# A change to a kernel

A Trainium2 kernel in raw Bass. Each change is traced through the code before it is run; then its result is given, and at the end why.

## The inputs

From the reference program:

~~~python
D_MODEL = 1024
BATCH = 1
SEQ = 256
DEPTH = 2
CHUNK = 64
Q_BLOCK = 128
HEAD_DIM = 64
ROPE_DIM = HEAD_DIM // 4
ROPE_THETA = 500000.0
RMS_EPS = 1e-6
A_HEADS = D_MODEL // (2 * HEAD_DIM)
A_WIDTH = A_HEADS * HEAD_DIM
B_HEADS = D_MODEL // (4 * HEAD_DIM)
B_QK_WIDTH = B_HEADS * 2 * HEAD_DIM
B_VDIM = 2 * HEAD_DIM
B_WIDTH = B_HEADS * B_VDIM
C_WIDTH = D_MODEL // 2
CONV_W = 3
D_HEADS = D_MODEL // (2 * HEAD_DIM)
D_WIDTH = D_HEADS * HEAD_DIM
D_LEFT_CHUNKS = 8
D_BAND = (D_LEFT_CHUNKS + 1) * CHUNK
REL_CLIP = 128
X_HEADS = 4
X_HEAD_DIM = D_MODEL // X_HEADS
N_MEM = 256
D_FF = 2816
N_EVEN = (DEPTH + 1) // 2
N_ODD = DEPTH // 2
EVEN_SIZES = (A_WIDTH, A_WIDTH, A_WIDTH, A_HEADS, B_QK_WIDTH, B_QK_WIDTH, B_WIDTH)
ODD_SIZES = (C_WIDTH, C_WIDTH, C_WIDTH, D_WIDTH, D_WIDTH, D_WIDTH)
EVEN_IN = 3 * A_WIDTH + A_HEADS + 2 * B_QK_WIDTH + B_WIDTH
ODD_IN = 3 * C_WIDTH + 3 * D_WIDTH
EVEN_MIX = A_WIDTH + B_WIDTH
ODD_MIX = C_WIDTH + D_WIDTH
RET_HEADS = 4
def setup_inputs(seed=0):
    out = dict(first_inputs(seed))
    for name, value in second_inputs(seed + 1).items():
        if name != "x":
            out[name + "_2"] = value
    return out
def setup_inputs(seed=0):
    import zlib
    import numpy as np
    out = dict(_drawn_inputs(seed))
    spreads = {}
    factors = {'odd_qk_gains': 8.0,
     'x_qk_gains': 4.244,
     'gla_b_a_2': 17.194,
     'ffn_post_norm_2': 2.785,
     'ffn_pre_norm_2': 3.062,
     'gla_w_a2_2': 2.703,
     'mix_norm_2': 2.764}
    for name, (base, spread) in spreads.items():
        noise = np.random.default_rng([zlib.crc32(name.encode()), seed]).standard_normal(out[name].shape)
        drawn = base * np.exp(spread * noise) if base else spread * noise
        out[name] = jnp.asarray(drawn.astype(out[name].dtype))
    for name, factor in factors.items():
        out[name] = (out[name] * factor).astype(out[name].dtype)
    return out
~~~

## The kernel

This version passes the check below. Parts that the changes do not touch are left out, as marked.

~~~python
from collections import namedtuple
from contextlib import ExitStack
import numpy as np
import concourse.bass as bass
from concourse import mybir
F32 = mybir.dt.float32
F32R = mybir.dt.float32r
I32 = mybir.dt.int32
ALU = mybir.AluOpType
ACT = mybir.ActivationFunctionType
AX = mybir.AxisListType
P = 128
T = 256
D = 1024
KB = D // P
FF = 2816
HB = FF // P
CW = 256
EPS = 1e-6
MEM_NORMS = 2
LAMBDA_INIT = 0.8 - 0.6 * float(np.exp(-0.0))
GATE, UP, OTHER = range(3)
RING = 4
BANKS = 4
# ... lines 25 to 27 left out
    def __init__(self):
        self.split = self.evac = self.chain = 0
        self.sums = None
class Counts:
    def __init__(self):
        self.norm = 0
        self.gen = 0
        self.fill = 0
        self.head = 0
        self.rot = 0
        self.att = 0
        self.pv = 0
        self.group = 0
        self.conv = 0
        self.mean = 0
        self.meanb = 0
Unit = namedtuple("Unit", "raw half k0 nk first last out mode src need slot free held")
VALUES = ("av", "bv", "dv", "rv", "ev", "gv")
Linear = namedtuple("Linear", "u0 u1 o0 o1")
def gain_columns():
    at, n = {}, 0
    for name, width in ([(f"ln{l}{j}", 8) for l in range(2) for j in range(5)]
                        + [("pre0", 8), ("pre1", 8), ("mix0", 8), ("mix1", 8), ("post0", 8), ("post1", 8), ("final", 8)]
                        + [("even", 4), ("odd", 2), ("subln", 1), ("x0", 4), ("x1", 4), ("conv", 12),
                           ("ba", 4), ("fb", 1)]):
        at[name] = n
        n += width
    return at, n
def plan_stream(io):
    loads, units, outs, lin = [], [], [], {}
    slot, holder = 0, [None] * RING
    def add(name, chunks, rows, mode, src, need, frees=lambda c: OTHER, width=CW):
# ... lines 60 to 78 left out
        lin[name] = Linear(u0, len(units), o0, len(outs))
    def cols(w, c0, n):
        return [(w, c0 + c) for c in range(0, n, CW)]
    gen, fill = 0, 0
    def ffn(f, gu, wo):
        nonlocal gen
        add(f"up{f}", gu, KB, "F", "hn", gen, lambda c: UP if c % 2 else GATE)
        add(f"down{f}", cols(wo, 0, D), HB, "F", "hid", f)
        gen += 1
    def project(w, *parts):
        for name, c0, width in parts:
            add(name, cols(w, c0, width), KB, "T" if name in VALUES else "F", "hn", gen)
    for n in range(2):
        def fused(w):
            return [x for c in range(0, FF, CW) for x in ((w, c), (w, FF + c))]
# ... lines 94 to 116 left out
        def paired(a, b):
            return [x for c in range(0, FF, CW) for x in ((a, c), (b, c))]
# ... lines 119 to 131 left out
def build(nc, io, out):
    loads, units, outs, lin = plan_stream(io)
    GC, NG = gain_columns()
    freed, count = [], [0, 0, 0]
    for _, kind in outs:
        count[kind] += 1
        freed.append((kind, count[kind]))
    last_of_load = {u.raw: i for i, u in enumerate(units)}
    last_reader = {}
    for i, u in enumerate(units):
        if u.src != "hid":
            last_reader[u.src, u.need] = i
    last_hid_reader = [lin[f"down{f}"].u1 - 1 for f in range(8)]
    with ExitStack() as ctx:
        def sb(name, shape, dt=F32):
            return ctx.enter_context(nc.sbuf_tensor(name, shape, dt))
        def sem(name):
            return ctx.enter_context(nc.semaphore(name))
        x = sb("x", [P, KB, T])
        hn_hi = sb("hn_hi", [P, KB, T], F32R)
        hn_lo = sb("hn_lo", [P, KB, T], F32R)
        mn_hi = sb("mn_hi", [P, KB, T], F32R)
        mn_lo = sb("mn_lo", [P, KB, T], F32R)
        raw = sb("raw", [P, RING, 8, CW])
        w_hi = sb("w_hi", [P, RING, 8, P], F32R)
        w_lo = sb("w_lo", [P, RING, 8, P], F32R)
        t1 = sb("t1", [P, KB, T])
        t2 = sb("t2", [P, KB, T])
        keep = sb("keep", [P, 16, T])
        prob = sb("prob", [P, 3, 2, T])
        probT = sb("probT", [P, 2, 2, T])
        gains = sb("gains", [P, NG])
        mats = sb("mats", [P, 7, P])
        colc = sb("colc", [P, 4])
        silu_g = sb("silu_g", [P, 2, T])
        hidf = sb("hidf", [P, 2, T])
# ... lines 168 to 171 left out
        with nc.sbuf_tensor("hid_hi", [P, HB, T], F32R) as hid_hi, nc.sbuf_tensor("hid_lo", [P, HB, T], F32R) as hid_lo:
            pass
        work = sb("work", [P, 2 * HB, T])
        ident, ones, ones64, perm_rope, perm_ret = (mats[:, i, :] for i in range(5))
        reverse = mats[:, 6, :]
        key_before = mats[:, 5, 0:64]
        eps_col, rope_freq = colc[:, 0:1], colc[:, 1:2]
        acc = ctx.enter_context(nc.psum_tensor("acc", [P, BANKS, 512], F32))
        wide = ctx.enter_context(nc.psum_tensor("wide", [P, 4, 512], F32))
        raw_in = [sem(f"raw_in{i}") for i in range(RING)]
        w_hi_ready, w_lo_ready, unit_done = sem("w_hi_ready"), sem("w_lo_ready"), sem("unit_done")
        gate_evac, out_evac = sem("gate_evac"), sem("out_evac")
        hn_hi_ready, hn_lo_ready = sem("hn_hi_ready"), sem("hn_lo_ready")
        mn_hi_ready, mn_lo_ready = sem("mn_hi_ready"), sem("mn_lo_ready")
        silu_done, hid_mul, hid_hi_ready, hid_lo_ready = sem("silu_done"), sem("hid_mul"), sem("hid_hi_ready"), sem("hid_lo_ready")
        squares_added = sem("squares_added")
        squares, sums_done, std_done, normed = sem("squares"), sem("sums_done"), sem("std_done"), sem("normed")
        const_in, mats_in, mem_in, x_in = sem("const_in"), sem("mats_in"), sem("mem_in"), sem("x_in")
        dve_chain, act_chain, pool_chain = sem("dve_chain"), sem("act_chain"), sem("pool_chain")
        head_sq, head_sums, head_std, head_normed = sem("head_sq"), sem("head_sums"), sem("head_std"), sem("head_normed")
        rot_done, rot_added = sem("rot_done"), sem("rot_added")
        scores, biased, expd, probs, turned, turned_copied = (
            sem("scores"), sem("biased"), sem("expd"), sem("probs"), sem("turned"), sem("turned_copied"))
        attended, att_out = sem("attended"), sem("att_out")
        masks_in, pos_in, lam_in, wa_in, tables_in = (
            sem("masks_in"), sem("pos_in"), sem("lam_in"), sem("wa_in"), sem("tables_in"))
        gate_step = sem("gate_step")
        rope_step = sem("rope_step")
        lam_step = sem("lam_step")
        conv_done = sem("conv_done")
        ret_s, ret_p, ret_o, ret_copied = sem("ret_s"), sem("ret_p"), sem("ret_o"), sem("ret_copied")
        gla_mm, gla_dve, gla_act = sem("gla_mm"), sem("gla_dve"), sem("gla_act")
        mean_off, mean_sums, mean_act, mean_normed = sem("mean_off"), sem("mean_sums"), sem("mean_act"), sem("mean_normed")
        final_out = sem("final_out")
        band_in, band_turned, band_masked = sem("band_in"), sem("band_turned"), sem("band_masked")
        memk_out = work[:, 0:8, :]
        memv = work[:, 8:16, :].rearrange("p b t -> p (b t)").rearrange("p (i n) -> p i n", i=2)
        cat = keep[:, 0:8, :]
        def vals(a, nb):
            return work[:, a:a + nb, :].rearrange("p b t -> p (b t)").rearrange("p (i n) -> p i n", i=2)
# ... lines 212 to 224 left out
        def band(h):
            return work[:, 8 + 2 * h:10 + 2 * h, :] if h < 4 else keep[:, 8 + 2 * (h - 4):10 + 2 * (h - 4), :]
        cum, ncum = keep[0:8, 14, :], keep[0:8, 15, :]
        def half(a, h):
            return work[64 * (h % 2):64 * (h % 2) + 64, a + h // 2, :]
        def attention(kind):
            def halves(v, b0):
                return [(h, [(v[:, :, 64 * h:64 * h + 64], 0, 64 * (h % 2))], [b0 + h // 2] if h % 2 else []) for h in range(8)]
# ... lines 233 to 248 left out
            def span(*names):
                return [i for name in names for i in range(lin[name].u0, lin[name].u1)]
            def project(*names):
                s.project(span(*names))
            def rms(gain=None):
                s.rms(c.norm, gain is not None and wants_column[c.gen - 1])
                c.norm += 1
            def residual(name, scale, gain):
                s.residual(c, name, scale, None if gain is None else GC[gain])
                c.gen += 1
            def head(src, nb, per, gain, before=(), after=()):
                s.head_norm(c, src, nb, per, gain, before, after)
                c.head += 1
            def att(kind, between=(), final=False):
                items, pvs, scale = attention(kind)
                s.attend(c, items, pvs, scale, between, final)
                c.att += len(items)
                c.pv += len(pvs)
                c.group += sum(1 for _, _, out in pvs if out)
            def mean(nb, per, gate, before=()):
                s.mean_norm(c, nb, per, gate, before)
                c.mean += 1
                c.meanb += nb
            def split_cat(a, b):
                s.cat_split(c, range(a, b))
            def rotate(src, perm, cs, sn, between=()):
                s.rotate(c, src, perm, cs, sn, between)
                c.rot += 4
# ... lines 277 to 349 left out
        def gain_col(g):
            name, i = g if isinstance(g, tuple) else (g, 0)
            return gains[:, GC[name] + i:GC[name] + i + 1]
        def out_ap(o):
            return acc[:, o % BANKS, 0:T]
        def wait_free(eng, o):
            if o >= BANKS:
                kind, n = freed[o - BANKS]
                eng.wait_ge((gate_evac, hid_mul, out_evac)[kind], n)
        name_of = {i: name for name, l in lin.items() for i in range(l.u0, l.u1)}
        def dest_ap(i):
            name, u = name_of[i], units[i]
            n = u.out - lin[name].o0
            if u.mode == "F":
                return work[:, dest[name] + n, :]
            return vals(dest[name], nblk[name])[:, u.half, CW * (n // 2):CW * (n // 2) + CW]
        def next_of(weave, done, step, steps):
            n = len(weave) * (step + 1) // steps
            return n + 1 if n < len(weave) and units[weave[n]].mode == "T" and units[weave[n]].half else n
        wants_column = [any(u.mode == "T" and u.src == "hn" and u.need == g for u in units) for g in range(14)]
        rcol = small[:, 46:48]
        g_q, g_k, g_v = work[:, 16:20, :], work[:, 20:24, :], vals(32, 8)
# ... lines 372 to 376 left out
        nmax = small[:, 16:22].rearrange("p (s q) -> p s q", s=3)
        rsum = small[:, 22:28].rearrange("p (s q) -> p s q", s=3)
        rinv = small[:, 28:34].rearrange("p (s q) -> p s q", s=3)
        rinv_lam = small[:, 34:36]
        lam_sum, lam_exp, neg_lam = small[:, 40:42], small[:, 42:44], small[:, 44:45]
        fills = {"hn": (hn_hi, hn_lo, hn_hi_ready, hn_lo_ready), "mn": (mn_hi, mn_lo, mn_hi_ready, mn_lo_ready)}
        def forget_z(i):
            return t2[0:8, 2 + i, :]
        block = ctx.enter_context(nc.Block())
        @block.sync
        def _(sp):
            sp.dma_start(gains[:, :], io["gains"]).then_inc(const_in, 16)
            sp.dma_start(x[:, :, :], io["x"].rearrange("(k p) t -> p k t", p=P)).then_inc(x_in, 16)
            for r, (src, nk, width) in enumerate(loads):
                if r == 1:
                    sp.dma_start(mats[:, :, :], io["mats"]).then_inc(mats_in, 16)
                    sp.dma_start(colc[:, :], io["cols"]).then_inc(mats_in, 16)
                if r >= RING:
                    sp.wait_ge(w_lo_ready, last_of_load[r - RING] + 1)
                sp.dma_start(raw[:, r % RING, 0:nk, 0:width], src).then_inc(raw_in[r % RING], 16)
            for k in range(0, KB, 2):
                sp.wait_ge(normed, KB * MEM_NORMS + k + 2)
                sp.dma_start(out.rearrange("(k p) t -> p k t", p=P)[:, k:k + 2, :], t1[:, k:k + 2, :]).then_inc(final_out, 16)
            sp.wait_ge(final_out, 16 * KB // 2)
        @block.tensor
        def _(pe):
            s = Stages()
            state = Progress()
            def unit(i):
                u = units[i]
                if u.first:
                    wait_free(pe, u.out)
                pe.wait_ge(w_hi_ready, i + 1)
# ... lines 410 to 413 left out
                else:
                    a_hi, a_lo, r_hi, r_lo = fills[u.src]
                fresh = u.src != "hid" and (i == 0 or (units[i - 1].src, units[i - 1].need) != (u.src, u.need))
                if u.mode == "F":
                    wh, wl = w_hi[:, u.slot], w_lo[:, u.slot]
                    bank = out_ap(u.out)
                    for j in range(u.nk):
                        if fresh:
                            pe.wait_ge(r_hi, 8 * u.need + j + 1)
                            pe.wait_ge(r_lo, 8 * u.need + j + 1)
                        nc.tensor.matmul(bank, wh[:, j, :], a_hi[:, u.k0 + j, :], start=u.first and j == 0, stop=False)
                        nc.tensor.matmul(bank, wh[:, j, :], a_lo[:, u.k0 + j, :], start=False, stop=False)
                    pe.wait_ge(w_lo_ready, i + 1)
                    for j in range(u.nk):
                        mm = nc.tensor.matmul(bank, wl[:, j, :], a_hi[:, u.k0 + j, :], start=False,
                                              stop=u.last and j == u.nk - 1)
                else:
                    if fresh:
# ... lines 432 to 443 left out
                mm.then_inc(unit_done, 1)
                if state.sums is not None and u.src == "hn" and i >= BANKS - 1:
                    sum_squares()
            def take(ids):
                for i in ids:
                    unit(i)
                    if units[i].last:
                        state.evac = freed[units[i].out][1]
            def sum_squares():
                i, column = state.sums
                state.sums = None
                pe.wait_ge(squares_added, 7 * (i + 1))
                mm = nc.tensor.matmul(wide[:, 0, 0:T], ones, t1[:, 0, :], start=True, stop=True)
                if column:
                    for t in range(2):
                        mm = nc.tensor.matmul(wide[:, 1, 2 * t:2 * t + 2], t1[:, 0, P * t:P * t + P], ones[:, 0:2],
                                              start=True, stop=True)
                mm.then_inc(sums_done, 1)
            def setup():
                pe.wait_ge(mats_in, 32)
            def rms(i, column):
                state.sums = (i, column)
            def write_out(gain):
                sum_squares()
            def residual(c, name, scale, gain):
                take(range(lin[name].u0, lin[name].u1))
            def ffn_up(f, n, c, gain):
                l = lin[f"up{f}"]
                for j, i in enumerate(range(l.u0, l.u1)):
                    unit(i)
                    if n is not None and j == 11:
                        pe.wait_ge(squares_added, 7 * (c.norm + 1))
                        nc.tensor.matmul(wide[:, 1, 0:T], ones, t1[:, 0, :], start=True, stop=True).then_inc(sums_done, 1)
# ... lines 477 to 490 left out
            def rotate(c, src, perm, cs, sn, between):
                if c.rot == 0:
                    pe.wait_ge(head_normed, c.head)
                else:
                    pe.wait_ge(out_evac, state.evac)
                if c.mean:
                    pe.wait_ge(mean_act, 6 * c.mean)
                for b in range(4):
                    pe_rot = nc.tensor.matmul(wide[:, b, :], perm, src[:, 2 * b:2 * b + 2, :].rearrange("p b t -> p (b t)"),
                                              start=True, stop=True)
                    pe_rot.then_inc(rot_done, 1)
                take(between)
            def attend(c, items, pvs, scale, between, final):
# ... lines 504 to 513 left out
                group, fresh, taken = c.group, True, 0
                for i in range(len(items) + 3):
                    if i < len(items):
                        q, k, bias, gate, _ = items[i]
# ... lines 518 to 558 left out
            def band_bias(c):
                pe.wait_ge(band_in, 16 * 9)
                pe.wait_ge(head_std, c.head)
                for h in range(8):
                    if h >= 4:
                        pe.wait_ge(band_masked, h - 3)
                    nc.tensor.matmul(wide[:, h % 4, :], reverse, band(h).rearrange("p q k -> p (q k)"), start=True, stop=True)\
                        .then_inc(band_turned, 1)
                pe.wait_ge(band_masked, 8)
            def retention(between):
                pe.wait_ge(rot_added, 8)
                pe.wait_ge(out_evac, state.evac)
                v, taken = vals(36, 4), 0
                for h in range(5):
# ... lines 573 to 605 left out
            def gla_gates(between):
                pe.wait_ge(wa_in, 16)
                pe.wait_ge(out_evac, freed[lin["gq"].o0][1])
                for h in range(4):
                    mm = nc.tensor.matmul(wide[:, h, 0:T], wa2[96:128, P * h:P * h + P], t2[96:128, 6, :], start=True, stop=True)
                mm.then_inc(gla_mm, 1)
                take(between)
# ... lines 613 to 626 left out
            def gla_outputs(between):
                pe.wait_ge(out_evac, state.evac)
                pe.wait_ge(gla_act, 7)
                pe.wait_ge(gla_dve, 5)
# ... lines 631 to 657 left out
            s.head_norm, s.rotate, s.attend = head_norm, rotate, attend
            s.retention, s.mean_norm = retention, mean_norm
            s.gla_gates, s.gla_scores, s.gla_outputs = gla_gates, gla_scores, gla_outputs
            order(s)
        @block.scalar
        def _(act):
            s = Stages()
            state = Progress()
            def link(ins):
                state.chain += 1
                ins.then_inc(act_chain, 1)
                act.wait_ge(act_chain, state.chain)
            def split_after(i):
                while state.split < len(units) and (units[state.split].free or 0) <= i + 1:
                    n, u = state.split, units[state.split]
                    act.wait_ge(raw_in[u.raw % RING], 16 * (u.raw // RING + 1))
                    if u.free is not None:
                        act.wait_ge(unit_done, u.free)
                    nc.scalar.activation(w_hi[:, u.slot, 0:u.nk, :], raw[:, u.raw % RING, 0:u.nk, P * u.half:P * u.half + P],
                                         ACT.Copy).then_inc(w_hi_ready, 1)
                    state.split = n + 1
            def take(ids):
                for i in ids:
                    if units[i].last:
                        state.evac = freed[units[i].out][1]
                    split_after(i)
            def logs():
                nc.scalar.preload_act_table_set("natural_log_exp_and_others")
            def rsqrt(out, mean_scale, sums, between):
                link(nc.scalar.activation(between, sums, ACT.Ln, scale=mean_scale, bias=eps_col))
                return nc.scalar.activation(out, between, ACT.Exp, scale=-0.5)
            def setup():
                act.wait_ge(const_in, 16)
                act.wait_ge(x_in, 16)
            def high(k, gain):
                nc.scalar.activation(hn_hi[:, k, :], x[:, k, :], ACT.Copy, scale=gains[:, gain + k:gain + k + 1])\
                    .then_inc(hn_hi_ready, 1)
            def square(k):
                nc.scalar.activation(t1[:, k, :], x[:, k, :], ACT.Square).then_inc(squares, 1)
            def first_fill(gain):
                for k in range(8):
                    high(k, gain)
                split_after(-1)
                for k in range(8):
                    square(k)
                act.wait_ge(mats_in, 32)
                act.wait_ge(lam_step, 1)
                nc.scalar.activation(lam_exp, lam_sum, ACT.Exp).then_inc(lam_step, 1)
                act.wait_ge(rope_step, 1)
                nc.scalar.activation(rope_s, hidf[:, 0:1, :], ACT.Sin).then_inc(rope_step, 1)
                nc.scalar.activation(hidf[:, 1:2, :], hidf[:, 0:1, :], ACT.Sin, scale=0.5).then_inc(rope_step, 1)
            def rms(i, column):
                logs()
                act.wait_ge(sums_done, i + 1)
                if column:
                    rsqrt(rcol, 1.0 / D, wide[:, 1, 0:4:2], small[:, 48:50])
                rsqrt(rstd[:, 0, :], 1.0 / D, wide[:, 0, 0:T], rstd[:, 1, :]).then_inc(std_done, 1)
            def residual(c, name, scale, gain):
# ... lines 716 to 719 left out
                for n in range(l.u0, l.u1):
                    u = units[n]
                    if n < l.u1 - 1:
                        split_after(n)
                    if u.last:
                        act.wait_ge(out_evac, freed[u.out][1])
                        if gain is not None:
                            high(u.out - l.o0, gain)
                        square(u.out - l.o0)
                split_after(l.u1 - 1)
            def ffn_up(f, n, c, gain):
                l = lin[f"up{f}"]
                if f:
                    act.wait_ge(unit_done, last_hid_reader[f - 1] + 1)
                for ch in range(FF // CW):
                    u0, m0 = l.u0 + 4 * ch, HB * f + 2 * ch
                    for h in range(2):
                        split_after(u0 + h)
                        act.wait_ge(gate_evac, m0 + h + 1)
                        nc.scalar.activation(silu_g[:, h, :], silu_g[:, h, :], ACT.Silu).then_inc(silu_done, 1)
                    for h in range(2):
                        split_after(u0 + 2 + h)
                        act.wait_ge(hid_mul, m0 + h + 1)
                        nc.scalar.activation(hid_hi[:, 2 * ch + h, :], hidf[:, h, :], ACT.Copy).then_inc(hid_hi_ready, 1)
                    if n is not None and ch == 1:
                        act.wait_ge(mem_in, 16 * (n + 1))
                        for k in range(8):
                            nc.scalar.activation(t1[:, k, :], keep[:, k, :], ACT.Square).then_inc(squares, 1)
                    if n is not None and ch == 3:
                        act.wait_ge(sums_done, c.norm + 1)
                        rsqrt(t2[:, 0, :], 1.0 / D, wide[:, 1, 0:T], t2[:, 1, :]).then_inc(std_done, 1)
# ... lines 751 to 755 left out
            def cat_split(c, blocks):
                if c.group:
                    act.wait_ge(att_out, c.group)
                act.wait_ge(head_normed, c.head)
                if c.conv:
                    act.wait_ge(conv_done, 4 * c.conv)
                act.wait_ge(unit_done, last_reader["mn", c.fill - 1] + 1)
                for k in blocks:
                    if c.mean:
                        act.wait_ge(mean_normed, c.meanb - len(blocks) + k + 1)
                    cat_split_blocks([k])
            def cat_split_blocks(blocks):
                for k in blocks:
                    nc.scalar.activation(mn_hi[:, k, :], cat[:, k, :], ACT.Copy).then_inc(mn_hi_ready, 1)
            def head_norm(c, src, nb, per, gain, before, after):
                act.wait_ge(out_evac, state.evac)
                act.wait_ge(gate_step, 4)
                if c.group:
# ... lines 774 to 813 left out
            def forget_gates(c):
                logs()
                act.wait_ge(gate_step, 1)
                nc.scalar.activation(forget_z(2), forget_z(1), ACT.Exp, scale=-1.0).then_inc(gate_step, 1)
                act.wait_ge(gate_step, 2)
                nc.scalar.activation(forget_z(2), forget_z(2), ACT.Ln, bias=1.0).then_inc(gate_step, 1)
            def mean_norm(c, nb, per, gate, before):
# ... lines 821 to 824 left out
                if c.mean:
                    take(before)
                act.wait_ge(out_evac, state.evac)
                nc.scalar.activation(gate, gate, ACT.Silu).then_inc(mean_act, 1)
                if not c.mean:
# ... lines 830 to 834 left out
            def rotate(c, src, perm, cs, sn, between):
                take(between)
# ... lines 837 to 854 left out
            def gla_scores(between):
                take(between[0:4])
                act.wait_ge(gla_mm, 2)
                nc.scalar.activation(g_kdecT.rearrange("p (a b) t -> p a (b t)", a=2), wide[:, 0:2, :], ACT.Copy)\
                    .then_inc(gla_act, 1)
                take(between[4:8])
            s.setup, s.rms, s.residual, s.ffn_up, s.project, s.first_fill = setup, rms, residual, ffn_up, take, first_fill
            s.cat_split, s.head_norm, s.attend, s.forget_gates = cat_split, head_norm, attend, forget_gates
            s.mean_norm, s.gla_gates, s.gla_scores, s.rotate = mean_norm, gla_gates, gla_scores, rotate
            s.retention = s.conv = s.gla_outputs = take
            s.band_bias = s.write_out = lambda *a: None
            order(s)
        @block.vector
        def _(dve):
            s = Stages()
            state = Progress()
            def link(ins):
                state.chain += 1
                ins.then_inc(dve_chain, 1)
                dve.wait_ge(dve_chain, state.chain)
            def split_after(i):
                while state.split < len(units) and (units[state.split].free or 0) <= i + 1:
                    n, u = state.split, units[state.split]
                    dve.wait_ge(w_hi_ready, n + 1)
                    if u.free is not None:
                        dve.wait_ge(unit_done, u.free)
                    nc.vector.tensor_tensor(w_lo[:, u.slot, 0:u.nk, :], raw[:, u.raw % RING, 0:u.nk, P * u.half:P * u.half + P],
                                            w_hi[:, u.slot, 0:u.nk, :].bitcast(F32), ALU.subtract).then_inc(w_lo_ready, 1)
                    state.split = n + 1
            def take(ids):
                for i in ids:
                    u, name = units[i], name_of[i]
                    dve.wait_ge(unit_done, i + 1)
                    ps = out_ap(u.out)
# ... lines 889 to 891 left out
                        ins = nc.vector.tensor_tensor(t2[96:128, 6, :], ps[96:128], rstd[96:128, 0, :], ALU.mult)
                    elif u.src == "mn":
                        ins = nc.vector.tensor_copy(dest_ap(i), ps)
                    elif u.mode == "F":
                        ins = nc.vector.tensor_tensor(dest_ap(i), ps, rstd[:, 0, :], ALU.mult)
                    else:
                        ins = nc.vector.tensor_scalar(dest_ap(i), ps, rcol[:, u.half:u.half + 1], None, ALU.mult)
                    ins.then_inc(out_evac, 1)
                    state.evac = freed[u.out][1]
                    split_after(i)
            def setup():
                dve.wait_ge(const_in, 16)
                dve.wait_ge(x_in, 16)
                link(nc.vector.tensor_scalar(gain_col("subln"), gain_col("subln"), 1.0 - LAMBDA_INIT, None, ALU.mult))
            def low(k, gen, gain):
                dve.wait_ge(hn_hi_ready, 8 * gen + k + 1)
                nc.vector.scalar_tensor_tensor(hn_lo[:, k, :], x[:, k, :], gains[:, gain + k:gain + k + 1],
                                               hn_hi[:, k, :].bitcast(F32), ALU.mult, ALU.subtract).then_inc(hn_lo_ready, 1)
            def first_fill(gain):
                for k in range(8):
                    low(k, 0, gain)
                split_after(-1)
                dve.wait_ge(mats_in, 32)
                dve.wait_ge(lam_in, 16)
                lp = prob[:, 0, 0, :].rearrange("p (a b d) -> p a b d", a=2, b=2)
                pr = prob[:, 1, 0, 0:128].rearrange("p (a d) -> p a d", a=2)
                link(nc.vector.tensor_tensor(pr, lp[:, :, 0, :], lp[:, :, 1, :], ALU.mult))
                nc.vector.tensor_reduce(lam_sum, pr, AX.X, ALU.add).then_inc(lam_step, 1)
                dve.wait_ge(pos_in, 16)
                a, n, m = hidf[:, 0, :], hidf[:, 1, :], silu_g[:, 0, :]
                link(nc.vector.tensor_copy(n, pos[:, :]))
                link(nc.vector.tensor_scalar(a, n, rope_freq, None, ALU.mult))
                link(nc.vector.tensor_scalar(n, a, 1.0 / TWO_PI, None, ALU.mult))
                link(nc.vector.tensor_scalar(n, n, ROUND, None, ALU.add))
                link(nc.vector.tensor_scalar(n, n, -ROUND, None, ALU.add))
                for part in TWO_PI_PARTS:
                    link(nc.vector.scalar_tensor_tensor(a, n, -part, a, ALU.mult, ALU.add))
                link(nc.vector.tensor_scalar(m, a, PI, -TWO_PI, ALU.is_gt, ALU.mult))
                link(nc.vector.tensor_tensor(a, a, m, ALU.add))
                link(nc.vector.tensor_scalar(m, a, -PI, TWO_PI, ALU.is_lt, ALU.mult))
                link(nc.vector.tensor_tensor(a, a, m, ALU.add))
                nc.vector.tensor_scalar(a, a, PI, -PI, ALU.min, ALU.max).then_inc(rope_step, 1)
                dve.wait_ge(lam_step, 2)
                link(nc.vector.tensor_tensor(neg_lam, lam_exp[:, 1:2], lam_exp[:, 0:1], ALU.subtract))
                link(nc.vector.tensor_scalar(neg_lam, neg_lam, -LAMBDA_INIT, None, ALU.add))
                dve.wait_ge(rope_step, 3)
                link(nc.vector.tensor_tensor(n, n, n, ALU.mult))
                link(nc.vector.tensor_scalar(rope_c, hidf[:, 1:2, :], -2.0, 1.0, ALU.mult, ALU.add))
            def rms(i, column):
                dve.wait_ge(std_done, i + 1)
            def write_out(gain):
                for k in range(8):
                    nc.vector.scalar_tensor_tensor(t1[:, k, :], x[:, k, :], gains[:, gain + k:gain + k + 1], rstd[:, 0, :],
                                                   ALU.mult, ALU.mult).then_inc(normed, 1)
            def cat_split(c, blocks):
                for k in blocks:
                    dve.wait_ge(mn_hi_ready, 8 * c.fill + k + 1)
                    nc.vector.tensor_tensor(mn_lo[:, k, :], cat[:, k, :], mn_hi[:, k, :].bitcast(F32), ALU.subtract)\
                        .then_inc(mn_lo_ready, 1)
            def residual(c, name, scale, gain):
                l, later = lin[name], []
                for n in range(l.u0, l.u1):
                    u = units[n]
                    if u.last:
                        k = u.out - l.o0
# ... lines 957 to 974 left out
                def scaled(h):
                    dve.wait_ge(unit_done, u0 + h + 1)
                    nc.vector.tensor_tensor(silu_g[:, h, :], out_ap(units[u0 + h].out), rstd[:, 0, :], ALU.mult)\
                        .then_inc(gate_evac, 1)
                def mul(h):
                    dve.wait_ge(unit_done, u0 + 2 + h + 1)
                    dve.wait_ge(silu_done, m0 + h + 1)
                    if m0:
                        dve.wait_ge(hid_hi_ready, m0 - 1 + h)
                        dve.wait_ge(hid_lo_ready, m0 - 1 + h)
                    nc.vector.tensor_tensor(hidf[:, h, :], silu_g[:, h, :], out_ap(units[u0 + 2 + h].out),
                                            ALU.mult).then_inc(hid_mul, 1)
                def low_hid(h):
                    dve.wait_ge(hid_hi_ready, m0 + h + 1)
                    dve.wait_ge(hid_mul, m0 + h + 1)
                    nc.vector.tensor_tensor(hid_lo[:, 2 * ch + h, :], hidf[:, h, :], hid_hi[:, 2 * ch + h, :].bitcast(F32),
                                            ALU.subtract).then_inc(hid_lo_ready, 1)
# ... lines 992 to 1002 left out
                        def mem_low(k):
                            dve.wait_ge(mn_hi_ready, 8 * c.fill + k + 1)
                            nc.vector.tensor_tensor(mn_lo[:, k, :], t1[:, k, :], mn_hi[:, k, :].bitcast(F32), ALU.subtract)\
                                .then_inc(mn_lo_ready, 1)
# ... lines 1007 to 1012 left out
            def head_norm(c, src, nb, per, gain, before, after):
                take(before)
                dve.wait_ge(head_std, c.head + 1)
                if not before:
                    dve.wait_ge(head_sq, c.head + 1)
                for b in range(nb):
                    r = t2[:, b // 2 if per == 256 else b, :]
                    ins = nc.vector.scalar_tensor_tensor(src[:, b, :], src[:, b, :], gain_col(gain[b]), r, ALU.mult, ALU.mult)
                ins.then_inc(head_normed, 1)
                take(after)
            def rotate(c, src, perm, cs, sn, between):
                if c.rot == 0:
                    dve.wait_ge(head_normed, c.head)
                else:
                    dve.wait_ge(tables_in, 16 * 3)
                    dve.wait_ge(out_evac, state.evac)
                for b in range(4):
                    pair = src[:, 2 * b:2 * b + 2, :]
# ... lines 1031 to 1039 left out
            def attend(c, items, pvs, scale, between, final):
# ... lines 1041 to 1046 left out
                for i in range(len(items) + 3):
# ... lines 1048 to 1078 left out
                    if i - 3 in pv_of and pvs[pv_of[i - 3]][2]:
# ... lines 1080 to 1082 left out
                        nc.vector.tensor_copy(cat[:, b[0]:b[-1] + 1, :],
                                              wide[:, 3, 0:T * len(b)].rearrange("p (b t) -> p b t", t=T)).then_inc(att_out, 1)
                        if final:
                            cat_split(c, b)
# ... lines 1087 to 1089 left out
            def forget_gates(c):
                dve.wait_ge(out_evac, state.evac)
                z, a, e, f = (forget_z(i) for i in range(4))
                link(nc.vector.tensor_scalar(z, z, gain_col("fb")[0:8], None, ALU.add))
                link(nc.vector.tensor_scalar(a, z, -1.0, None, ALU.mult))
                nc.vector.tensor_tensor(a, a, z, ALU.max).then_inc(gate_step, 1)
                dve.wait_ge(gate_step, 3)
                link(nc.vector.scalar_tensor_tensor(f, z, 0.0, e, ALU.min, ALU.subtract))
                link(nc.vector.memset(a, 1.0))
                link(nc.vector.tensor_tensor_scan(z, a, f, 0.0, ALU.mult, ALU.add))
                nc.vector.tensor_scalar(cum, z, 8.0, None, ALU.mult)
                nc.vector.tensor_scalar(ncum, z, -8.0, None, ALU.mult).then_inc(gate_step, 1)
            def band_bias(c):
                for h in range(8):
                    dve.wait_ge(band_turned, h + 1)
                    for qt in range(2):
                        ins = nc.vector.tensor_tensor(band(h)[:, qt, :], wide[:, h % 4, T * (1 - qt):T * (1 - qt) + T],
                                                      chunked_odd[:, qt, :], ALU.add)
                    ins.then_inc(band_masked, 1)
            def conv(ids):
                cb, cc, ch, y = work[:, 24:28, :], work[:, 28:32, :], work[:, 32:36, :], t1[:, 0:4, :]
                w = gains[:, GC["conv"]:GC["conv"] + 12]
                dve.wait_ge(out_evac, state.evac)
                for b in range(4):
                    link(nc.vector.tensor_tensor(ch[:, b, :], cc[:, b, :], ch[:, b, :], ALU.mult))
# ... lines 1115 to 1174 left out
            def gla_scores(between):
                dve.wait_ge(out_evac, state.evac)
                dve.wait_ge(gla_act, 6)
                flat = lambda v: v.rearrange("p h t -> p (h t)")
# ... lines 1179 to 1217 left out
        @block.gpsimd
        def _(pool):
            s = Stages()
            def add_squares(i):
                for k in range(1, 8):
                    pool.wait_ge(squares, 8 * i + k + 1)
                    if 7 * i + k > 1:
                        pool.wait_ge(squares_added, 7 * i + k - 1)
                    nc.gpsimd.tensor_tensor(t1[:, 0, :], t1[:, 0, :], t1[:, k, :], ALU.add).then_inc(squares_added, 1)
            def setup():
                pool.dma_start(prob[:, 0, 0, :], io["lam"].partition_broadcast(P)).then_inc(lam_in, 16)
                pool.dma_start(pos[:, :], io["positions"].partition_broadcast(P)).then_inc(pos_in, 16)
                pool.dma_start(keep[:, 0:8, :], io["mem"].rearrange("(k p) t -> p k t", p=P)).then_inc(mem_in, 16)
                pool.dma_start(causal, io["masks"][:, 0:2, :]).then_inc(masks_in, 16)
                pool.dma_start(chunked, io["masks"][:, 2:4, :]).then_inc(masks_in, 16)
                nc.gpsimd.memset(wa2[96:128, :], 0.0).then_inc(pool_chain, 1)
                pool.wait_ge(pool_chain, 1)
                pool.dma_start(wa2[112:128, :], io["wa2"]).then_inc(wa_in, 16)
            def first_fill(gain):
                add_squares(0)
            def ffn_up(f, n, c, gain):
                if f == 1:
                    pool.wait_ge(mn_lo_ready, 8 * c.fill)
                    pool.dma_start(keep[:, 0:8, :], io["mem"].rearrange("(k p) t -> p k t", p=P)).then_inc(mem_in, 16)
                if n is not None:
                    add_squares(c.norm)
            def residual(c, name, scale, gain):
                add_squares(c.norm)
                if name == "down2":
                    pool.wait_ge(unit_done, lin[name].u1)
                    pool.dma_start(chunked_odd, io["masks"][:, 2:4, :]).then_inc(band_in, 16)
                    for h in range(8):
                        b = io["band"]
                        skew = bass.AP(b.tensor, 512 * h, [[1, P], [P, 2], [1, T]])
                        pool.dma_start(band(h), skew).then_inc(band_in, 16)
                if name == "down4":
                    pool.wait_ge(unit_done, lin[name].u1)
                    pool.dma_start(work[:, 0:4, :], io["rotations"]).then_inc(tables_in, 16)
                    pool.dma_start(dil_bias, io["masks"][:, 4:6, :]).then_inc(tables_in, 16)
                    pool.dma_start(keep[:, 8:16, :], io["decay"]).then_inc(tables_in, 16)
            def gla_gates(between):
                nc.gpsimd.memset(carry, 1.0).then_inc(pool_chain, 1)
                pool.wait_ge(pool_chain, 2)
                nc.gpsimd.memset(carry.rearrange("p h t -> p (h t)").rearrange("p (c j) -> p c j", j=64)[:, :, 0:1], 0.0)\
                    .then_inc(pool_chain, 1)
                nc.gpsimd.memset(g_scores, 0.0).then_inc(pool_chain, 1)
            s.setup, s.first_fill, s.ffn_up, s.residual, s.gla_gates = setup, first_fill, ffn_up, residual, gla_gates
            s.rms = s.project = s.head_norm = s.attend = s.mean_norm = s.cat_split = s.rotate = lambda *a: None
            s.forget_gates = s.band_bias = s.conv = s.retention = s.gla_scores = s.gla_outputs = s.write_out = lambda *a: None
            order(s)
PI = float(np.float32(np.pi))
TWO_PI = 2.0 * float(np.pi)
TWO_PI_PARTS = (6.28125, 1014 * 2.0 ** -19, TWO_PI - 6.28125 - 1014 * 2.0 ** -19)
ROUND = 1.5 * 2.0 ** 23
def constants():
    f32 = np.float32
    p = np.arange(P)
    mats = np.zeros((P, 7, P), f32)
    mats[:, 0] = np.eye(P)
    mats[:, 1] = 1.0
    mats[:, 2] = (p[:, None] // 64) == (p[None, :] // 64)
    for m in range(P):
        if m % 64 < 8:
            mats[m + 8, 3, m] = -1.0
        elif m % 64 < 16:
            mats[m - 8, 3, m] = 1.0
# ... lines 1284 to 1287 left out
    cols = np.zeros((P, 4), f32)
# ... lines 1289 to 1309 left out
def lay_out(inputs):
    GC, NG = gain_columns()
    gains = np.zeros((P, NG), np.float32)
    def put(name, v):
        gains[:, GC[name]:GC[name] + v.shape[1]] = v
    def blocks(v):
        return v.reshape(-1, P).T
    def twice(v):
        return np.concatenate([v, v], axis=-1).T
# ... lines 1319 to 1338 left out
_WEIGHTS = ["ffn1_w_in", "ffn1_w_out", "ffn2_w_in", "ffn2_w_out", "even_w_in", "even_w_out", "odd_w_in", "odd_w_out",
            "x_w_q", "x_w_kv", "x_w_o", "ffn_pre_w_gate_2", "ffn_pre_w_up_2", "ffn_pre_w_down_2", "ab_w_in_2",
            "ab_w_out_2", "gla_w_in_2", "gla_w_out_2", "ffn_post_w_gate_2", "ffn_post_w_up_2", "ffn_post_w_down_2"]
def kernel(**inputs):
    import concourse.bacc as _bacc
    from concourse.bass_utils import run_bass_kernel_spmd as _run
    inputs = {k: np.asarray(v) for k, v in inputs.items()}
    arrays = {**lay_out(inputs), **constants(), **{n: inputs[n] for n in _WEIGHTS}}
    arrays = {f"in_{k}": np.ascontiguousarray(v) for k, v in arrays.items()}
    nc = _bacc.Bacc("TRN2", target_bir_lowering=False, num_devices=1)
    io = {k[3:]: nc.dram_tensor(k, a.shape, mybir.dt.from_np(a.dtype), kind="ExternalInput").ap() for k, a in arrays.items()}
    out = nc.dram_tensor("out", (D, T), F32, kind="ExternalOutput").ap()
    build(nc, io, out)
    r = _run(nc, [arrays], core_ids=[0])
    return np.ascontiguousarray(r.results[0]["out"].T)[None]
~~~

## The check

Each version is built for the chip and then run in the instruction-level simulator with its race detector on. The run must end, and the outputs must be finite and agree with the reference within bounds. A version can fail by a data race, a semaphore race, a deadlock, NaN or inf, wrong values, a read of memory that it has not written, or a refusal by the build. The simulator fills memory that was never written with NaN and refuses most reads of bytes that still belong to an earlier tile. The race detector takes semaphore waits and drains, with what follows from them, as order. Queue order serves between TensorE's matmuls and transposes, except in the row-tile case below; on another engine it does not order a compute instruction's write after an earlier compute instruction's read, whatever the distance. It also counts as data races, when nothing orders them, two engines on one PSUM bank and 32-partition quadrant, reads included; two matmuls from different row tiles of one tiling mode into one bank and quadrant; and two Pool instructions in which different Q7 cores both read or both write the same 16 partitions, the cores being counted from each operand's start partition. A wait on an engine's compute instruction covers its earlier compute instructions. Most reads of SBUF or PSUM bytes last written under another tensor's name are refused, padding included.

## Change 1, to the kernel above

~~~diff
--- before.py
+++ after.py
@@ -386,14 +386,16 @@
         @block.sync
         def _(sp):
             sp.dma_start(gains[:, :], io["gains"]).then_inc(const_in, 16)
-            sp.dma_start(x[:, :, :], io["x"].rearrange("(k p) t -> p k t", p=P)).then_inc(x_in, 16)
             for r, (src, nk, width) in enumerate(loads):
-                if r == 1:
-                    sp.dma_start(mats[:, :, :], io["mats"]).then_inc(mats_in, 16)
-                    sp.dma_start(colc[:, :], io["cols"]).then_inc(mats_in, 16)
                 if r >= RING:
                     sp.wait_ge(w_lo_ready, last_of_load[r - RING] + 1)
                 sp.dma_start(raw[:, r % RING, 0:nk, 0:width], src).then_inc(raw_in[r % RING], 16)
+                if r == 0:
+                    for k in range(0, KB, 4):
+                        sp.dma_start(x[:, k:k + 4, :], io["x"].rearrange("(k p) t -> p k t", p=P)[:, k:k + 4, :]).then_inc(x_in, 16)
+                if r == 2:
+                    sp.dma_start(mats[:, :, :], io["mats"]).then_inc(mats_in, 16)
+                    sp.dma_start(colc[:, :], io["cols"]).then_inc(mats_in, 16)
             for k in range(0, KB, 2):
                 sp.wait_ge(normed, KB * MEM_NORMS + k + 2)
                 sp.dma_start(out.rearrange("(k p) t -> p k t", p=P)[:, k:k + 2, :], t1[:, k:k + 2, :]).then_inc(final_out, 16)
@@ -453,6 +455,8 @@
                 i, column = state.sums
                 state.sums = None
                 pe.wait_ge(squares_added, 7 * (i + 1))
+                if i == 0:
+                    pe.wait_ge(mats_in, 32)
                 mm = nc.tensor.matmul(wide[:, 0, 0:T], ones, t1[:, 0, :], start=True, stop=True)
                 if column:
                     for t in range(2):
@@ -460,7 +464,7 @@
                                               start=True, stop=True)
                 mm.then_inc(sums_done, 1)
             def setup():
-                pe.wait_ge(mats_in, 32)
+                pass
             def rms(i, column):
                 state.sums = (i, column)
             def write_out(gain):
@@ -667,8 +671,8 @@
                 state.chain += 1
                 ins.then_inc(act_chain, 1)
                 act.wait_ge(act_chain, state.chain)
-            def split_after(i):
-                while state.split < len(units) and (units[state.split].free or 0) <= i + 1:
+            def split_after(i, stop=len(units)):
+                while state.split < stop and (units[state.split].free or 0) <= i + 1:
                     n, u = state.split, units[state.split]
                     act.wait_ge(raw_in[u.raw % RING], 16 * (u.raw // RING + 1))
                     if u.free is not None:
@@ -688,14 +692,16 @@
                 return nc.scalar.activation(out, between, ACT.Exp, scale=-0.5)
             def setup():
                 act.wait_ge(const_in, 16)
-                act.wait_ge(x_in, 16)
             def high(k, gain):
                 nc.scalar.activation(hn_hi[:, k, :], x[:, k, :], ACT.Copy, scale=gains[:, gain + k:gain + k + 1])\
                     .then_inc(hn_hi_ready, 1)
             def square(k):
                 nc.scalar.activation(t1[:, k, :], x[:, k, :], ACT.Square).then_inc(squares, 1)
             def first_fill(gain):
+                split_after(-1, 2)
                 for k in range(8):
+                    if k % 4 == 0:
+                        act.wait_ge(x_in, 16 * (k // 4 + 1))
                     high(k, gain)
                 split_after(-1)
                 for k in range(8):
@@ -872,8 +878,8 @@
                 state.chain += 1
                 ins.then_inc(dve_chain, 1)
                 dve.wait_ge(dve_chain, state.chain)
-            def split_after(i):
-                while state.split < len(units) and (units[state.split].free or 0) <= i + 1:
+            def split_after(i, stop=len(units)):
+                while state.split < stop and (units[state.split].free or 0) <= i + 1:
                     n, u = state.split, units[state.split]
                     dve.wait_ge(w_hi_ready, n + 1)
                     if u.free is not None:
@@ -901,14 +907,16 @@
                     split_after(i)
             def setup():
                 dve.wait_ge(const_in, 16)
-                dve.wait_ge(x_in, 16)
                 link(nc.vector.tensor_scalar(gain_col("subln"), gain_col("subln"), 1.0 - LAMBDA_INIT, None, ALU.mult))
             def low(k, gen, gain):
                 dve.wait_ge(hn_hi_ready, 8 * gen + k + 1)
                 nc.vector.scalar_tensor_tensor(hn_lo[:, k, :], x[:, k, :], gains[:, gain + k:gain + k + 1],
                                                hn_hi[:, k, :].bitcast(F32), ALU.mult, ALU.subtract).then_inc(hn_lo_ready, 1)
             def first_fill(gain):
+                split_after(-1, 2)
                 for k in range(8):
+                    if k % 4 == 0:
+                        dve.wait_ge(x_in, 16 * (k // 4 + 1))
                     low(k, 0, gain)
                 split_after(-1)
                 dve.wait_ge(mats_in, 32)
@@ -1227,6 +1235,7 @@
             def setup():
                 pool.dma_start(prob[:, 0, 0, :], io["lam"].partition_broadcast(P)).then_inc(lam_in, 16)
                 pool.dma_start(pos[:, :], io["positions"].partition_broadcast(P)).then_inc(pos_in, 16)
+                pool.wait_ge(raw_in[3], 16)
                 pool.dma_start(keep[:, 0:8, :], io["mem"].rearrange("(k p) t -> p k t", p=P)).then_inc(mem_in, 16)
                 pool.dma_start(causal, io["masks"][:, 0:2, :]).then_inc(masks_in, 16)
                 pool.dma_start(chunked, io["masks"][:, 2:4, :]).then_inc(masks_in, 16)
~~~

### Trace

1. The diff, hunk by hunk.
- Sync queue: the single `x` DMA becomes two, blocks 0-3 and 4-7, issued after load 0, each adding 16 to `x_in`. The `mats`/`colc` DMAs move from before load 1 to after load 2.
- PE `sum_squares`: `pe.wait_ge(mats_in, 32)` when `i == 0`; PE `setup` loses that wait.
- ACT `split_after`: new `stop` argument. `setup` loses its `x_in` wait; `first_fill` splits units 0-1 first, then waits `x_in` 16 at k=0 and 32 at k=4.
- DVE: the same three alterations.
- Pool `setup`: `pool.wait_ge(raw_in[3], 16)` before the `mem` DMA.

2. Sync order by hand. The queue holds gains, load 0, x[0:4], x[4:8], load 1, load 2, mats, colc, load 3; then at r=4 it reaches `sp.wait_ge(w_lo_ready, last_of_load[0] + 1)`. Nothing before r=4 waits. Could r=4 block on something issued only later? It needs the low splits of load 0's units. Those need `raw_in[0]` and the splits by ACT and DVE, and all of x, gains and the mats are already issued. No cycle arises here.

3. Shapes of the x DMAs. `x[:, k:k + 4, :]` is [128, 4, 256], and the rearranged source `[:, k:k + 4, :]` is [128, 4, 256]. The trips are k=0 and k=4, together covering blocks 0-7, with a total of 32 on `x_in`. The partition is dim 0 and the last dim is contiguous. Every byte of `x` is still written.

4. What do the waits on `x_in` mean?
ACT: at k=0 `act.wait_ge(x_in, 16)`, then `high(0..3)` reads `x[:, 0..3, :]`; at k=4 it waits for 32, then reads blocks 4-7. DVE has the same pair around `low`.
The increments are two DMAs, `.then_inc(x_in, 16)` each, issued back to back on the sync queue. No wait stands between the first and the second, so both are in flight together. The suspicion is whether 16 can be reached without the first DMA having landed.
The Trainium skill's DMA page says each engine that a DMA uses posts its own increment, completion is not FIFO per issuing engine, and two in-flight DMAs sharing one semaphore can fill each other's count.
Both have 128 as the slowest dim, so each uses 16 engines. If engines 0-7 have posted both increments and engines 8-15 none, `x_in` is 16, while the partitions of x[0:4] served by engines 8-15 are stale. Eight and eight meet the wait.

5. Does another wait order it? On ACT, `setup` now waits only for `const_in`, and `split_after(-1, 2)` waits for the `raw_in` of the first units' loads. Load 0 was issued before x, and says nothing about x's landing. On DVE, `low` also waits `hn_hi_ready`, which follows ACT's own read, hence rests on the same wait. So the wait for 16 can be met by increments of either DMA. The wait for 32 is sound, being the total. The suspicion stands: a semaphore race, with a read of x[0:4] that is unordered with the first DMA as its consequence.

6. Do the other shared DMA semaphores show the same form? `mats_in` takes two DMAs, and every printed wait is for 32, the total. `tables_in` is waited at `16 * 3` and `band_in` at `16 * 9`, also totals. `final_out` gets four increments of 16 and is waited at `16 * KB // 2` = 64, the total. `mem_in` is waited at 16 while its second DMA comes later, but that DMA is issued behind `pool.wait_ge(mn_lo_ready, 8 * c.fill)`, after the first copy was consumed. `raw_in` is per ring slot, with the reload behind `w_lo_ready`. None has two DMAs in flight under a wait for part of the sum; the new `x_in` wait does.

7. Moved mats. PE reads `ones` in `sum_squares`, where i=0 now waits 32. Later PE reads of `mats` come behind it in PE program order if `i == 0` is the first use. The call order is in `order`, left out; `first_fill` uses `add_squares(0)`, which fits norm 0. ACT and DVE keep `wait_ge(mats_in, 32)` in `first_fill` before using `colc`. ACT's `rms` follows that wait. No fault is seen in these lines.

8. `split_after(-1, 2)`. Trips on both engines: state.split 0 then 1, provided `free` is None or 0; then it stops. The second call, `split_after(-1)`, resumes at 2. ACT emits `w_hi_ready` for units in the same numbering, and DVE waits n+1 = 1, 2. ACT's first splits need only raw data, and DVE's need only ACT's. ACT's `high` does not depend on DVE, so there is no cycle. `raw` was written by load 0 (and load 1 if unit 1 uses it) before `raw_in` reaches 16. The counts `hn_hi_ready` 1-8 and `hn_lo_ready` 1-8 keep their order.

9. Reads of x after the fill. ACT's `square(k)` follows its wait for 32. DVE's `low` for k>=4 follows 32. Later writers of x lie in `residual`, partly left out, but behind both engines' waits for all of x. Pool reads t1 through `squares`. These close on the 32.

10. Pool's wait. `raw_in[3]` reaches 16 with load 3, which the sync engine issues without waiting. Load 7 adds to it only after `w_lo_ready` for load 3's last unit, which follows `raw_in[3]` at 16, so only load 3 can meet Pool's wait. `lam` and `pos` are issued before it, so DVE's `lam_in` and `pos_in` do not depend on it. `mem`, the masks and `wa2` come later but still behind their own semaphores. Pool's first `add_squares` also starts after load 3, and `squares_added` only delays PE's sums. PE's units need no Pool count before `sum_squares`, so there is no deadlock.

11. Weighing. The mats move, the partial split and the Pool wait close. The wait `x_in >= 16` with two unordered DMAs adding to `x_in` is present on every schedule as a wait that different increments can meet, ahead of any numerical effect. The stale read is its possible consequence; a wrong value needs unlucky timing. The forecast is a failure by a semaphore race on `x_in`, met at the first `high` or `low` of the fill.

Verdict before the run: it fails with a semaphore race (chance of passing: 7 in 100).

### Result

The version failed with a semaphore race.

~~~text
SemaphoreRace: Activation (I-21994) waits for semaphore $125 x_in >= 16, which can be met by SP (I-54) (incremented it to 16) and also by SP (I-55) (incremented it to 32): on hardware the wait may pass after either.
~~~

## Trying a fix

Steps 4 and 5 found it: I-54 and I-55 are the sync queue's two x DMAs, both adding to $125 `x_in`, and Activation's wait for 16 at I-21994 accepts either. Each half needs its own semaphore; DVE's same wait is mended too.

~~~diff
--- before.py
+++ after.py
@@ -188,4 +188,5 @@
         squares, sums_done, std_done, normed = sem("squares"), sem("sums_done"), sem("std_done"), sem("normed")
         const_in, mats_in, mem_in, x_in = sem("const_in"), sem("mats_in"), sem("mem_in"), sem("x_in")
+        x_late = sem("x_late")
         dve_chain, act_chain, pool_chain = sem("dve_chain"), sem("act_chain"), sem("pool_chain")
         head_sq, head_sums, head_std, head_normed = sem("head_sq"), sem("head_sums"), sem("head_std"), sem("head_normed")
@@ -393,5 +394,6 @@
                 if r == 0:
                     for k in range(0, KB, 4):
-                        sp.dma_start(x[:, k:k + 4, :], io["x"].rearrange("(k p) t -> p k t", p=P)[:, k:k + 4, :]).then_inc(x_in, 16)
+                        sp.dma_start(x[:, k:k + 4, :], io["x"].rearrange("(k p) t -> p k t", p=P)[:, k:k + 4, :])\
+                            .then_inc(x_late if k else x_in, 16)
                 if r == 2:
                     sp.dma_start(mats[:, :, :], io["mats"]).then_inc(mats_in, 16)
@@ -702,5 +704,5 @@
                 for k in range(8):
                     if k % 4 == 0:
-                        act.wait_ge(x_in, 16 * (k // 4 + 1))
+                        act.wait_ge(x_late if k else x_in, 16)
                     high(k, gain)
                 split_after(-1)
@@ -917,5 +919,5 @@
                 for k in range(8):
                     if k % 4 == 0:
-                        dve.wait_ge(x_in, 16 * (k // 4 + 1))
+                        dve.wait_ge(x_late if k else x_in, 16)
                     low(k, 0, gain)
                 split_after(-1)
~~~

Each half of `x` now has one DMA, one semaphore and a wait for its full 16, so no other increment can meet either wait. Both engines still wait for both halves before later uses of `x`. The new risk is one more semaphore, small unless left-out lines use many. A second fault could hide in the moved `mats_in` wait if left-out `order` uses the matrices earlier; the printed calls make that unlikely. Chance of passing: 92 in 100.

The patched version passed the check.

The run confirms the cure: with `x_in` and `x_late` each fed by one DMA, the race is gone and no second fault showed in the simulator; a chip was not tried. The split load, moved `mats`, early split and Pool's wait all stay, so the patch gives up only one more semaphore. DVE's changed wait was not run alone. No other printed wait shows the slip.

## Why change 1 failed

The deciding rule is on the Trainium skill's DMA page: each engine's +1 arrives on its own, so only the full total of the DMAs in flight on one semaphore shows that all has landed. Before the change one DMA fed `x_in`, and `act.wait_ge(x_in, 16)` in `setup` was its total. Under the failing version's wait, by that page, a chip could read stale `x` into `hn_hi`.

The trace in hindsight. The forecast was right. Steps 4 and 5 decided it and hold, though which load feeds unit 1 lies in partly left-out `plan_stream`. Step 6's "None has two DMAs in flight under a wait for part of the sum" passes over `masks_in`, which takes two DMAs and whose waits are left out, so the printed lines do not show the claim. Steps 7 and 9 rest partly on the left-out `order` and on left-out lines of `residual`. The patched version's pass settles, for the simulator, the doubts about the moved `mats`, the early split and Pool's new wait, all of which it keeps.

To carry over. When a change splits one DMA into several in flight together, check each wait on their shared semaphore: while they are in flight together, only the full total is safe. A wait for an earlier part needs a semaphore of its own, or the later DMA must be ordered after that wait or after the increments that the wait counts.
